# A change to a kernel

A Trainium2 kernel in raw Bass. Each change is traced through the code before it is run; then its result is given, and at the end why.

## The inputs

From the reference program:

~~~python
D_MODEL = 1024
BATCH = 1
SEQ = 512
DEPTH = 2
N_MEM = 256
HEAD_DIM = 64
ROPE_DIM = HEAD_DIM // 4
ROPE_THETA = 500000.0
RMS_EPS = 1e-6
N_TOK_HEADS = 12
N_MEM_HEADS = 4
MIX_WIDTH = (N_TOK_HEADS + N_MEM_HEADS) * HEAD_DIM
MEM_Q = N_MEM_HEADS * HEAD_DIM
D_FF = ((8 * D_MODEL // 3 + 255) // 256) * 256
Q_BLOCK = 128
DSA_KV_RANK = 128
DSA_NOPE = HEAD_DIM - ROPE_DIM
IDX_HEADS = 8
IDX_DIM = 64
DSA_TOPK_MAX = 256
DSA_COLS = [N_TOK_HEADS * HEAD_DIM, DSA_KV_RANK, ROPE_DIM,
            IDX_HEADS * IDX_DIM, IDX_DIM, IDX_HEADS, MEM_Q]
NSA_GROUPS = 2
NSA_HPG = N_TOK_HEADS // NSA_GROUPS
CMP_LEN = 32
CMP_STRIDE = 16
CMP_HIDDEN = 128
SLC_LEN = 64
SLC_TOP_MAX = 16
WIN = 512
NSA_Q_BLOCK = 64
FORCE_SCORE = 1e9
NSA_KV = NSA_GROUPS * HEAD_DIM
NSA_COLS = [N_TOK_HEADS * HEAD_DIM, NSA_KV, NSA_KV, NSA_KV, NSA_KV, NSA_KV, NSA_KV,
            N_TOK_HEADS * 3, MEM_Q]
N_A = (DEPTH + 1) // 2
N_B = DEPTH // 2
N_MIXERS = 2
N_GLA_LAYERS = (DEPTH + 1) // 2
def setup_inputs(seed=0):
    out = dict(first_inputs(seed))
    for name, value in second_inputs(seed + 1).items():
        if name != "x":
            out[name + "_2"] = value
    return out
def setup_inputs(seed=0):
    import zlib
    import numpy as np
    out = dict(_drawn_inputs(seed))
    spreads = {}
    factors = {'mem_norm': 8.0,
     'dsa_ckv_norm': 4.453,
     'nsa_cmp_pos_k': 64.0,
     'gla_b_gate_up_2': 8.0,
     'swa_sinks_2': 8.0,
     'ffn_norm': 3.913,
     'nsa_cmp_pos_v': 5.606,
     'nsa_cmp_k_w1': 4.038,
     'nsa_cmp_k_w2': 3.84}
    for name, (base, spread) in spreads.items():
        noise = np.random.default_rng([zlib.crc32(name.encode()), seed]).standard_normal(out[name].shape)
        drawn = base * np.exp(spread * noise) if base else spread * noise
        out[name] = __import__('jax').numpy.asarray(drawn.astype(out[name].dtype))
    for name, factor in factors.items():
        out[name] = (out[name] * factor).astype(out[name].dtype)
    return out
~~~

## The kernel

This version passes the check below. Parts that the changes do not touch are left out, as marked.

~~~python
from collections import namedtuple
from contextlib import ExitStack
import numpy as np
import concourse.bass as bass
from concourse import mybir
F32 = mybir.dt.float32
F32R = mybir.dt.float32r
BF16 = mybir.dt.bfloat16
I32 = mybir.dt.int32
ALU = mybir.AluOpType
ACT = mybir.ActivationFunctionType
AX = mybir.AxisListType
P = 128
SEQ, D, N_MEM, DEPTH = 512, 1024, 256, 2
KT = D // P
TT = SEQ // P
HD, ROPE = 64, 16
TOK_HEADS, MEM_HEADS = 12, 4
# ... lines 19 to 23 left out
CMP_PAIRS = 16
# ... lines 25 to 30 left out
SCALE = HD ** -0.5
# ... lines 32 to 83 left out
JOB, CHUNK, SMALL = {}, {}, {}
_chunks = _small = 0
for _name, _c in JOBS:
    CHUNK[_name], SMALL[_name] = _chunks, _small
# ... lines 88 to 142 left out
    for n, (kind, pairs, pair) in enumerate(passes):
# ... lines 144 to 170 left out
def program(nc, A):
    with ExitStack() as ctx:
# ... lines 173 to 212 left out
        with ExitStack() as s:
            q1 = sb("q1", [P, 6, SEQ], where=s)
            qmem1 = sb("qmem1", [P, 2, SEQ], where=s)
            k_nsa = [sb(f"k_nsa_{part}", [P, 4, SEQ], F32R, s) for part in ("hi", "lo")]
            v_nsa = sb("v_nsa", [P, TT, 4, HD + 1], where=s)
            gates = sb("gates", [P, TT, 3 * TOK_HEADS], where=s)
# ... lines 219 to 227 left out
            nsa_mask = sb("nsa_mask", [P, SEQ], BF16, s)
# ... lines 229 to 239 left out
            q_nsa = sb("q_nsa", [P, TOK_HEADS, SEQ], F32R, s)
# ... lines 241 to 295 left out
        diag = sb("diag", [P, SEQ])
# ... lines 297 to 305 left out
        masks_b = sb("masks_b", [P, 2 * P + TT * 32], BF16)
# ... lines 307 to 322 left out
        root, inv_root = rinv[:, 0:TT], oscale[:, 0:TT]
# ... lines 324 to 327 left out
        bank = [ctx.enter_context(nc.psum_tensor(f"bank{b}", [P, SEQ], F32)) for b in range(8)]
        score_bank, probT_bank, o_bank = bank[2:4] + bank[0:2], bank[4:6], bank[6:8]
        def output_place(kind, u, g):
            return o_bank[g // TT % 2][:, HD * (u % TT):HD * (u % TT + 1)]
        def group_sums(n):
            return o_bank[n // TT % 2][:, 0:TT * (HD + 1)].rearrange("p (a n) -> p a n", a=TT)
        def in_group(t, unit):
# ... lines 335 to 341 stand in the diff
        rstd_late = spare
        x_root_bank, gate_bank = bank[5], bank[2:5] + bank[6:7]
        def concat_of(n):
            return (cat_hi, cat_lo) if n < 2 else (h_hi, h_lo)
        def state_bank(n):
            return bank[2 + n % 4][:, 0:2 * P]
# ... lines 348 to 385 left out
        cmp_turned, cmp_moved, cmp_valued, cmp_inverted, cmp_out = (sem("cmp_" + n) for n in ("turned", "moved", "valued", "inverted", "out"))
        gated_made, gated_added = sem("gated_made"), sem("gated_added")
        q_rounded, q_split, k_rounded, k_split = sem("q_rounded"), sem("q_split"), sem("k_rounded"), sem("k_split")
        scores_ready, max_ready, probs_ready = sem("scores_ready"), sem("max_ready"), sem("probs_ready")
# ... lines 390 to 412 left out
        def wait_evacuated(eng, name, later=0):
            n = JOB[name]
            eng.wait_ge(evacuated[n % 2], n // 2 + 1 + later)
        def wait_product(eng, name, later=0):
            chunks = dict(JOBS)[name]
            if chunks:
                eng.wait_ge(chunks_used, CHUNK[name] + chunks + later)
            else:
                eng.wait_ge(small_done, SMALL[name] + 1)
        def of(name):
            return bank[OWN[name] if name in OWN else JOB[name] % 2]
# ... lines 424 to 485 left out
        def _(pool):
# ... lines 487 to 490 left out
            def rests(t, end):
                while t < end and t % RING:
                    rest(t)
                    t += 1
                loops = (end - t) // RING
                if loops:
                    with pool.Fori(0, loops) as i:
                        for u in range(RING):
                            rest(t + u, RING, i)
                for t in range(t + loops * RING, end):
                    rest(t)
# ... lines 502 to 515 left out
            def compressed_queries_scaled(p):
                pool.wait_ge(roped, 8 + p)
                nc.gpsimd.tensor_tensor(q1[:, p, :], q1[:, p, :], rstd_nsa[:, :], ALU.mult).then_inc(q1_scaled, 1)
            def add_gated(k):
# ... lines 520 to 523 left out
                pool.wait_ge(cmp_out, head + 1)
                pool.wait_ge(gated_made, k + 1)
                for b in range(2):
                    if b:
                        pool.wait_ge(gated_added, 2 * k + 1)
                    nc.gpsimd.tensor_tensor(out, out, src[:, :, b, :], ALU.add).then_inc(gated_added, 1)
# ... lines 530 to 534 left out
            def add_sink(kind, pair, u, i):
                head, four = heads_before(kind, u), slice(slot_of(kind, u), slot_of(kind, u) + TT)
                pool.wait_ge(sink_ready, head + 1 + 2 * i)
                nc.gpsimd.tensor_tensor(oscale[:, four], psum_p[:, four], sinkexp[:, four], ALU.add).then_inc(sum_ready, 1)
# ... lines 539 to 552 left out
            def norms(start, names):
                for name in names:
                    end = CHUNK[FIRST[name]] + AHEAD
                    rests(start, end)
# ... lines 557 to 559 left out
            def index_scores(qt, between):
# ... lines 561 to 565 left out
                for h in range(IDX_HEADS):
# ... lines 567 to 572 left out
                    nc.gpsimd.tensor_tensor(tile, tile, weighed[c % 2][:, 0:n], ALU.add).then_inc(idx_added, 1)
            rests(0, 7)
            pool.wait_ge(roped, 5)
            rests(7, 8)
# ... lines 577 to 579 left out
            rests(8, 9)
# ... lines 581 to 584 left out
            end = CHUNK["wo0.0"] + AHEAD
            rests(start, end - 1)
            pool.wait_ge(q_split, 2)
            memory_queries_scaled(0, qmem0, rstd_dsa)
            for l in range(DEPTH):
                memory_scaled(l)
# ... lines 591 to 599 stand in the diff
                add_gated(k)
            start = norms(end, ["mlppre0", "mixpre1"])
            end = CHUNK["mix1.0"] + AHEAD
            rests(start, end - 1)
            def first_pair_then_all(at):
                pool.wait_ge(q_split, 26)
                attention_begin(at)
                rests(end - 1, end)
# ... lines 608 to 610 left out
            rests(start, N_CHUNKS)
        @block.tensor
        def _(pe):
# ... lines 614 to 625 left out
            def filler(n, out):
                for _ in range(n):
                    nc.tensor.matmul(out[:, 0:3 * P], ident_b[:, :], masks_b[:, :], start=True, stop=True)
# ... lines 629 to 662 left out
            def column_tile(name, hs=(h_hi, h_lo), n=SEQ, last=True, norm=None, gla=False):
                t = CHUNK[name]
                bank_free(JOB[name])
                chunk_ready(t)
                for k in range(0 if norm else KT):
                    if gla:
                        pe.wait_ge(go_split, k + 1)
                    r = three(of(name)[:, 0:n], slot(t, k), (hs[0][:, k, :], hs[1][:, k, :]), k == 0, last and k == KT - 1)
                if norm:
                    r = after_post(of(name)[:, :], t, norm) if norm in AFTER_ADD else after_norm(of(name)[:, 0:n], t, hs, norm)
                if last:
                    r.then_inc(chunks_used, 1)
            def token_tiles(name, chunks, tiles, hs=(h_hi, h_lo)):
                t = CHUNK[name]
# ... lines 677 to 716 left out
            def inverse_roots(job, n=SEQ):
# ... lines 718 to 720 left out
                spread(of(job), inv_root, n // P).then_inc(small_done, 1)
# ... lines 722 to 734 left out
            def inverse_late(name):
                pe.wait_ge(inverse_ready, INVERSES.index(f"inv.{name}") + 1)
                spread(x_root_bank if name == "x" else late_inverse_bank, mean_sq if name == "mixpre0" else inv_root).then_inc(late_inverse, 1)
# ... lines 738 to 742 left out
            def index_scores(qt):
                for h in range(IDX_HEADS):
# ... lines 745 to 747 left out
                    elif n >= 14:
# ... lines 749 to 752 left out
            def group_scores(unit):
                rows, l, pair = slice(HD * (unit.head % 2), HD * (unit.head % 2) + HD), int(unit.kind == "mem1"), unit.head // 2
                queries, out = slice(unit.qt * P, (unit.qt + 1) * P), score_bank[unit.n % 4]
# ... lines 756 to 758 left out
                if unit.kind.startswith("mem"):
                    pe.wait_ge(mem_scaled, l + 1)
                    pe.wait_ge(mem_q_scaled, 2 * l + pair + 1)
                    nc.tensor.matmul(out[:, 0:n], (qmem0, qmem1)[l][rows, pair, queries], k_mem[rows, l, pair, :],
# ... lines 763 to 779 left out
            def group_values(units):
                if units[0].n >= 8:
                    pe.wait_ge(o_done, units[0].n - 2)
                for place, unit in enumerate(units):
                    pe.wait_ge(probT_ready[unit.n % 2], unit.n // 2 + 2)
                    weights, kts = in_group(probT_groups, unit), key_tiles(unit.kind, unit.qt)
                    for n, kt in enumerate(kts):
                        if unit.kind == "dsa":
                            v = dsa_v[:, kt, :]
                        elif unit.kind == "nsa":
# ... lines 790 to 808 left out
            def compressed_scores(p):
                out = score_bank[p % 2]
                pe.wait_ge(q1_scaled, p + 1)
                if p >= 2:
                    pe.wait_ge(cmp_shifted, p - 1)
                of_blocks = masks_b[:, 2 * P:3 * P].rearrange("p (a c) -> p a c", a=TT).unsqueeze(2).to_broadcast([P, TT, 2, 32])
                nc.tensor.matmul(out[:, 0:2 * P], ident_b[:, :], of_blocks, start=True, stop=False)
                for a in range(TT):
                    r = nc.tensor.matmul(out[:, 64 * a:64 * a + 64], q1[:, p, a * P:(a + 1) * P], k_cmp[:, p // 3, :], start=False, stop=a == TT - 1)
                r.then_inc(cmp_scored, 1)
            def compressed_transposes(p):
                pe.wait_ge(cmp_weighed, p + 1)
                if p >= 2:
                    pe.wait_ge(cmp_moved, p - 1)
                for hh in range(2):
                    part = slice(hh * P, (hh + 1) * P)
                    r = nc.tensor.transpose(probT_bank[p % 2][:, part], prob[:, p % 2, part], ident[:, :])
# ... lines 826 to 843 stand in the diff
                        compressed_transposes(p + 1)
                    if p == pairs - 1:
                        begin(0)
                    compressed_values(p)
                begin(1)
            def scores(kind, pair, u, i):
# ... lines 850 to 852 left out
                out = score_bank[bank_of(kind, u)]
# ... lines 854 to 883 left out
            def attention_begin(at, banks_free):
# ... lines 885 to 888 left out
                filler(2, o_bank[1])
# ... lines 890 to 901 left out
            def concat(n, prefix, kind, units, follow, hs):
                o_tok, t = output_of(kind), CHUNK[follow]
# ... lines 904 to 923 left out
            def up(prefix, tiles, norm):
                n0, t0 = JOB[f"{prefix}.0"], CHUNK[f"{prefix}.0"]
# ... lines 926 to 932 left out
                if norm:
                    column_tile(f"{prefix}.0", norm=norm)
# ... lines 935 to 939 left out
            def up_late(prefix, tiles, norm):
                n0, t0 = JOB[f"{prefix}.0"], CHUNK[f"{prefix}.0"]
# ... lines 942 to 960 left out
            def down(prefix, hi, lo, tiles, per_tile, step, before):
                n0, t0 = JOB[f"{prefix}.0"], CHUNK[f"{prefix}.0"]
# ... lines 963 to 978 left out
            def memory_keys(l, j):
                pe.wait_ge(mem_rest if l else mem_split, KT)
                column_tile(f"mk{l}.{j}", (mem_hi[l], mem_lo[l]), N_MEM)
            def around(name, middle):
                t = CHUNK[name]
                bank_free(JOB[name])
                chunk_ready(t)
                for k in range(KT):
                    if k in middle:
                        middle[k]()
                    r = three(of(name)[:, :], slot(t, k), (h_hi[:, k, :], h_lo[:, k, :]), k == 0, k == KT - 1)
                r.then_inc(chunks_used, 1)
# ... lines 991 to 993 left out
            column_tile("kx", norm="attn0")
            column_tile("qidx0")
            around("qidx1", {2: lambda: sum_late("attn0")})
# ... lines 997 to 1000 left out
            around("qidx2", {3: lambda: sum_late("mem", 2)})
            turn("qidx1")
            column_tile("qidx3")
# ... lines 1004 to 1014 left out
            around("ckv", {3: scores_after_filler})
# ... lines 1016 to 1019 left out
            column_tile("qmem0.0")
# ... lines 1021 to 1036 left out
            def query_tile(j, middle={}):
                name = f"q0.{j}"
                t = CHUNK[name]
# ... lines 1040 to 1054 left out
            around("qmem0.1", {3: lambda: query_turn(5)})
# ... lines 1056 to 1065 left out
            for l in range(DEPTH):
                if l == 1:
# ... lines 1068 to 1075 left out
                    column_tile("ks", norm="attn1")
                    sum_late("attn1")
                    column_tile("kc")
                    inverse_late("attn1")
                    column_tile("vc")
                    column_tile("kw")
                    column_tile("q1.0")
                    rope("ks")
                    column_tile("q1.1")
                    hidden(0, "cmp_hk")
                    rope("kw")
                    column_tile("q1.2")
                    hidden(1, "cmp_hv")
                    column_tile("q1.3")
                    bank_free(JOB["cmp_k"])
                    wait_evacuated(pe, "cmp_hk")
                    nc.tensor.matmul(of("cmp_k")[:, 0:2 * N_CMP], cmp_w2k[:, :], cmp_hk[:, :], start=True, stop=True).then_inc(small_done, 1)
                    bank_free(JOB["cmp_v"])
                    wait_evacuated(pe, "cmp_hv")
                    for g in range(2):
                        r = nc.tensor.matmul(of("cmp_v")[:, g * HD:(g + 1) * HD], cmp_hv[:, g, :, :].rearrange("p a c -> p (a c)"),
# ... lines 1097 to 1099 left out
                    column_tile("q1.4")
                    rope("q1.1")
                    column_tile("q1.5")
                    rope("q1.2")
                    token_tiles("vsw.a", 0, (0, 1))
                    rope("q1.3")
                    token_tiles("vsw.b", 2, (2, 3))
                    rope("q1.4")
                    column_tile("gates")
# ... lines 1109 to 1117 stand in the diff
                        if half == 0:
                            pe.wait_ge(cmp_shifted, TOK_HEADS // 2)
                            pe.wait_ge(q_split, 24)
                        else:
# ... lines 1122 to 1129 stand in the diff
                    attention_by_groups(1)
                concat(l, f"cat{l}", f"mem{l}", UNIT0[f"mem{l}"] + 16, f"wo{l}.0", (cat_hi, cat_lo))
                for j in range(1, KT):
                    column_tile(f"wo{l}.{j}", (cat_hi, cat_lo))
                up_late(f"up{l}", 2 * FT, f"ffn{l}")
                down(f"down{l}", act_hi, act_lo, FT, 3, 4, FT * l)
            column_tile("glr", norm="mixpre0")
# ... lines 1137 to 1142 left out
            t = CHUNK["gk0"]
# ... lines 1144 to 1150 left out
            column_tile("gk1")
# ... lines 1152 to 1157 left out
            around("gq0", {4: lambda: gate_logits(1)})
            around("gq1", {4: lambda: gate_logits(2)})
            around("gk2", {4: lambda: gate_logits(3)})
            for name in GLA_QK[5:]:
                column_tile(name)
# ... lines 1163 to 1217 left out
            for stage, h in GLA_STAGES:
                if stage == "gate" and h == 5:
                    around("gg5", {4: lambda: gla_states(3)})
                elif stage == "gate":
                    column_tile(f"gg{h}")
                elif stage == "keys":
                    gla_keys(h)
                elif stage == "states" and h < 3:
                    gla_states(h)
                elif stage == "outputs":
                    gla_outputs(h)
                elif stage == "turn":
                    gla_turn(h)
            for l in range(DEPTH):
                if l == 1:
                    column_tile("sk", norm="mixpre1")
                    column_tile("sv")
                    t = CHUNK["sq0"]
# ... lines 1236 to 1244 left out
                    to_tokens("sv", diag)
                    for j in range(1, KT):
                        column_tile(f"sq{j}")
# ... lines 1248 to 1255 left out
                for j in range(l, KT):
                    column_tile(f"mix{l}.{j}", (h_hi, h_lo) if l else (gla_hi, gla_lo), gla=not l and not j)
# ... lines 1258 to 1267 left out
        def _(act):
# ... lines 1269 to 1278 left out
            def product(name, c=None):
                n = dict(JOBS)[name]
                if n:
                    split_ahead(CHUNK[name] + n - 1)
                wait_product(act, name)
            def move(name, out, src=None, func=ACT.Copy, **how):
                product(name)
                nc.scalar.activation(out, of(name)[:, 0:SEQ] if src is None else src, func, **how).then_inc(evacuated[JOB[name] % 2], 1)
# ... lines 1287 to 1291 left out
            def deviation(job, n=SEQ, scale=1.0):
                if job[4:] in ROOTED:
                    wait_evacuated(act, job)
                    nc.scalar.activation(root[:, :], inv_root[:, :], ACT.Sqrt).then_inc(root_ready, 1)
# ... lines 1296 to 1359 left out
            def group_exponentials(unit):
# ... lines 1361 to 1365 left out
                nc.scalar.activation(weights, score_bank[unit.n % 4][:, 0:weights.shape[1]], ACT.Exp, bias=nmax[:, s4:s4 + 1],
# ... lines 1367 to 1387 left out
            def compressed_exponentials(p):
# ... lines 1389 to 1391 left out
                by_heads = prob[:, p % 2, 0:2 * P].rearrange("p (h a c) -> p a h c", h=2, a=TT)
                nc.scalar.activation(by_heads, c_shift[:, p % 2, :, :].rearrange("p (a h) c -> p a h c", h=2), ACT.Exp,
                                     scale=-1.0).then_inc(cmp_weighed, 1)
            def compressed_move(p):
                act.wait_ge(cmp_turned, p + 1)
# ... lines 1397 to 1403 stand in the diff
                compressed_move(0)
                for p in range(pairs - 1):
# ... lines 1406 to 1411 stand in the diff
                g, s4 = UNIT0[kind] + pair * per + u, slot_of(kind, u)
                act.wait_ge(max_ready, g + 1 + per * i)
                act.wait_ge(transposed, g + 1 + per * i)
                n = P * len(key_tiles(kind, qt))
                nc.scalar.activation(prob[:, g % 2, 0:n], score_bank[bank_of(kind, u)][:, 0:n], ACT.Exp, bias=nmax[:, s4:s4 + 1],
                                     scale=-1.0, accum_out=psum_p[:, s4:s4 + 1]).then_inc(probs_ready, 1)
                if u % TT == TT - 1:
                    four = slice(s4 - TT + 1, s4 + 1)
                    act.wait_ge(sink_shifted, heads_before(kind, u) + 1 + 2 * i)
                    nc.scalar.activation(sinkexp[:, four], sink_shift[:, four], ACT.Exp).then_inc(sink_ready, 1)
# ... lines 1422 to 1457 left out
            def up_gated(l):
                t0 = CHUNK[f"up{l}.0"]
# ... lines 1460 to 1469 left out
            def up_relu(l, half):
                t0, n0 = CHUNK[f"mup{l}{half}.0"], JOB[f"mup{l}{half}.0"]
# ... lines 1472 to 1481 left out
            def down(prefix, per_tile, step, name, src):
                t0, n0 = CHUNK[f"{prefix}.0"], JOB[f"{prefix}.0"]
# ... lines 1484 to 1570 left out
            index_logits(2, {0: lambda: split_to(9), 3: memory_keys_then_split, 4: ckv_root,
                             6: lambda: move_now("qmem0.0", qmem0[:, 0, :], scale=SCALE)})
# ... lines 1573 to 1599 left out
            def round_rotated0(j):
                act.wait_ge(q_turned, j + 1)
                round_queries("dsa", j, of(f"q0.{j}"), scale=SCALE)
            for j in range(5):
                split_ahead(CHUNK[f"q0.{j}"])
            for j in range(2):
                round_rotated0(j)
            split_ahead(CHUNK["q0.5"])
            for j in range(2, 5):
                round_rotated0(j)
            split_ahead(CHUNK["qmem0.1"])
            call(ACT.Exp)
            round_rotated0(5)
            move("qmem0.1", qmem0[:, 1, :], scale=SCALE)
            attention_by_groups(0)
            for l in range(DEPTH):
                if l == 1:
# ... lines 1617 to 1622 left out
                    move("ks", k_raw[:, 0, :])
                    root_late("attn1")
                    for name in ("kc", "vc"):
                        split_ahead(CHUNK[name])
                    def round_rotated(j):
                        act.wait_ge(roped, 8 + j)
                        round_queries("nsa", j, q1r[:, j % 2, :])
                    move("kw", k_raw[:, 1, :])
                    move("q1.0", q1[:, 0, :], scale=SCALE)
                    move("q1.1", q1[:, 1, :], scale=SCALE)
                    act.wait_ge(roped, 6)
                    round_keys(k_raw[:, 0, :], k_nsa[0][:, 0:2, :])
                    move("cmp_hk", cmp_hk[:, :], of("cmp_hk")[:, 0:2 * N_CMP], ACT.Gelu_apprx_tanh)
                    move("q1.2", q1[:, 2, :], scale=SCALE)
# ... lines 1637 to 1639 left out
                    move("cmp_hv", cmp_hv[:, :, :, 0:N_CMP], hidden.unsqueeze(2).to_broadcast([P, 2, TT, N_CMP]), ACT.Gelu_apprx_tanh)
                    move("q1.3", q1[:, 3, :], scale=SCALE)
                    product("cmp_k")
                    for hh in range(2):
                        rows = slice(HD * hh, HD * hh + HD)
                        r = nc.scalar.activation(k_cmp[rows, :, 32 * hh:32 * hh + N_CMP],
                                                 of("cmp_k")[rows, 0:2 * N_CMP].rearrange("p (g c) -> p g c", g=2), ACT.Copy)
                    r.then_inc(evacuated[JOB["cmp_k"] % 2], 1)
                    product("cmp_v")
                    for a in range(TT):
                        rows = slice(32 * a, 32 * a + 32)
                        r = nc.scalar.activation(v_cmp[rows, :, a * HD:(a + 1) * HD],
                                                 of("cmp_v")[rows, 0:2 * HD].rearrange("p (g n) -> p g n", g=2), ACT.Copy)
                    r.then_inc(evacuated[JOB["cmp_v"] % 2], 1)
                    for j in range(4, 6):
                        move(f"q1.{j}", q1[:, j, :], scale=SCALE)
                        round_rotated(j - 4)
                    act.wait_ge(inverse_ready, INVERSES.index("inv.attn1") + 1)
                    def values(name, first):
                        product(name)
                        for n in range(2):
                            src = of(name)[:, n * 2 * P:(n + 1) * 2 * P].rearrange("p (b n) -> p b n", b=4)
                            r = nc.scalar.activation(v_nsa[:, first + n, :, 0:HD], src, ACT.Identity, scale=inv_root[:, first + n:first + n + 1])
                        r.then_inc(evacuated[JOB[name] % 2], 1)
                    values("vsw.a", 0)
# ... lines 1665 to 1680 stand in the diff
                    split_ahead(CHUNK[f"wo{l}.{j}"])
                    wait_evacuated(act, f"wo{l}.{j}")
                    nc.scalar.activation(h_hi[:, j, :], x[:, j, :], ACT.Identity, scale=col(f"ffn{l}", j)).then_inc(gain_rounded, 1)
                    square(j, f"ffn{l}", x[:, j, :])
                root_late(f"ffn{l}")
# ... lines 1686 to 1689 left out
            move("glr", glr[:, :])
            split_ahead(CHUNK["gk0"])
            act.wait_ge(mean_made, 1)
            nc.scalar.activation(rinv[:, 0:2 * TT], oscale[:, 0:2 * TT], ACT.Sqrt, bias=eps[:, 0:1]).then_inc(root_ready, 1)
            def gate_exponentials(h):
# ... lines 1695 to 1699 left out
                nc.scalar.activation(g_ab[:, :], g_ab[:, :], ACT.Exp, scale=-1.0).then_inc(act_step, 1)
# ... lines 1701 to 1704 left out
                nc.scalar.activation(g_exp[:, :], g_cum[:, :], ACT.Exp, scale=1.0 / GATE_NORM).then_inc(g_exped, 1)
                nc.scalar.activation(g_inv[:, :], g_cum[:, :], ACT.Exp, scale=-1.0 / GATE_NORM).then_inc(g_exped, 1)
                act.wait_ge(g_diffed, h + 1)
                nc.scalar.activation(g_end[:, :], g_end[:, :], ACT.Exp, scale=1.0 / GATE_NORM).then_inc(g_exped, 1)
# ... lines 1709 to 1715 left out
            for name in GLA_QK:
                if name[1] == "k":
                    move(name, gk[:, int(name[2]), :])
                else:
                    move(name, gq[:, int(name[2]), :, 0, :], by_chunk(of(name)[:, :]))
# ... lines 1721 to 1729 left out
            for stage, h in GLA_STAGES:
# ... lines 1731 to 1734 left out
                elif stage == "keys":
                    name = f"gket{h}"
                    move(name, k_endT[:, h % 2, :, :], of(name)[:, :].rearrange("p (a n) -> p a n", a=TT))
                elif stage == "outputs":
# ... lines 1739 to 1749 left out
                elif stage == "split":
# ... lines 1751 to 1754 left out
            for l in range(DEPTH):
                if l == 1:
                    split_ahead(CHUNK["sk"])
                    root_late("mixpre1")
                    split_ahead(CHUNK["sv"])
                    act.wait_ge(swa_biased, 1)
                    round_keys(sk[:, :], k_swa[0])
                    split_ahead(CHUNK["sq0"])
                    move("svT", sv[:, :, :], of("svT")[:, :].rearrange("p (a n) -> p a n", a=TT))
                    for j in range(KT - 1):
                        split_ahead(CHUNK[f"sq{j}"])
                        act.wait_ge(swa_biased, j + 3)
                        round_queries("swa0", j, sq_q[:, j, :])
                    split_ahead(CHUNK[f"sq{KT - 1}"])
# ... lines 1769 to 1776 left out
                for j in range(KT):
                    split_ahead(CHUNK[f"mix{l}.{j}"])
# ... lines 1779 to 1802 left out
        def _(dve):
            steps = [0]
            def step(ins):
                steps[0] += 1
                ins.then_inc(dve_step, 1)
                dve.wait_ge(dve_step, steps[0])
            def zero_sum(name):
                nc.vector.memset(sum_tile(name)[:, :], 0.0).then_inc(sq_added, 1)
            def add_square(k, name, n=SEQ, per=0, i=0):
# ... lines 1812 to 1815 left out
                nc.vector.tensor_tensor(acc, acc, square_of(name, k, n), ALU.add).then_inc(sq_added, 1)
            def roots_on_diagonal(job, n=SEQ):
                a = n // P
                if job[4:] in ROOTED:
                    wait_product(dve, job)
                    nc.vector.tensor_tensor(inv_root[:, :], of(job)[:, 0:TT], eps_out[:, :], ALU.add).then_inc(evacuated[JOB[job] % 2], 1)
                    dve.wait_ge(root_ready, ROOTED.index(job[4:]) + 1)
                wait_evacuated(dve, job)
                nc.vector.reciprocal(inv_root[:, 0:a], root[:, 0:a]).then_inc(inverse_ready, 1)
# ... lines 1825 to 1839 left out
            def rope(name, tables=(rope_c, rope_s)):
# ... lines 1841 to 1846 left out
                if name in TURNED:
                    dve.wait_ge(turned, TURNED.index(name) + 1)
                    step(nc.vector.tensor_tensor(turned_bank(name)[:, :], turned_bank(name)[:, :], tables[1][:, :], ALU.mult))
                    nc.vector.tensor_tensor(out, t[:, 0, :], turned_bank(name)[:, :], ALU.add).then_inc(roped, 1)
# ... lines 1851 to 1857 left out
                nc.vector.tensor_tensor(out, t[:, 0, :], t[:, 1, :], ALU.add).then_inc(roped, 1)
# ... lines 1859 to 1885 left out
            def masked_minimum(src, mask, least, s4):
                dve.sem_inc(masking, 1)
                nc.vector.tensor_tensor_reduce(src, src, mask, -1.0, least, ALU.add, ALU.min, nmax[:, s4:s4 + 1]).then_inc(max_ready, 1)
# ... lines 1889 to 1904 left out
            def group_output(stream, k):
# ... lines 1906 to 1910 left out
                if kind == "nsa":
# ... lines 1912 to 1916 left out
                    nc.vector.reciprocal(rinv[:, four], oscale[:, four]).then_inc(oscale_ready, 1)
# ... lines 1918 to 1924 left out
                nc.vector.reciprocal(rinv[:, four], sums[:, :, HD]).then_inc(rinv_ready, 1)
# ... lines 1926 to 1956 left out
            def compressed_output(p):
                outs = compressed_outputs(p)
                dve.wait_ge(cmp_valued, p + 1)
                if p:
                    dve.wait_ge(cmp_out, 2 * p)
# ... lines 1962 to 1967 left out
                nc.vector.reciprocal(scales, scales).then_inc(cmp_inverted, 1)
                dve.wait_ge(cmp_inverted, 3 * p + 3)
                for hh in range(2):
                    c = (2 * p + hh) * HD
                    nc.vector.tensor_tensor(o_tok1[:, :, c:c + HD], outs[hh][:, 0:TT * HD].rearrange("p (a n) -> p a n", a=TT),
                                            c_scale[:, hh, :, :].to_broadcast([P, TT, HD]), ALU.mult).then_inc(cmp_out, 1)
            def compressed_attention(before_outputs):
                pairs = TOK_HEADS // 2
                for p in range(2):
                    compressed_maxima(p)
                before_outputs()
                for p in range(pairs):
                    if p + 2 < pairs:
                        compressed_maxima(p + 2)
                    compressed_output(p)
            def maximum(kind, pair, u, i):
# ... lines 1984 to 1994 left out
                if u % TT == TT - 1:
# ... lines 1996 to 1999 left out
                    nc.vector.tensor_scalar(sink_shift[:, four], nmax[:, four], sinks[:, bass.ds(head, 1)], None, ALU.add).then_inc(sink_shifted, 1)
            def output(kind, pair, u, i):
# ... lines 2002 to 2007 left out
                if u % TT == TT - 2:
                    dve.wait_ge(sum_ready, head + 1 + 2 * i)
                    nc.vector.reciprocal(rinv[:, four], oscale[:, four]).then_inc(rinv_ready, 1)
# ... lines 2011 to 2038 left out
            def inverse_late(name, out):
                dve.wait_ge(root_ready, ROOTED.index(name) + 1)
                nc.vector.reciprocal(inv_root, root).then_inc(inverse_ready, 1)
# ... lines 2042 to 2077 left out
            def down(prefix, per_tile, step_, name, dst, add):
# ... lines 2079 to 2082 left out
                with dve.Fori(0, KT // step_) as i:
                    for j in range(step_):
# ... lines 2085 to 2097 left out
                        if name == "final":
                            dve.wait_ge(gained_sq_done, j + 1 + step_ * i)
                            dve.wait_ge(gained_sq_added, j + 2 + step_ * i)
                            nc.vector.tensor_tensor(spare[:, :], spare[:, :], tmp[:, j % 2, :], ALU.add).then_inc(gained_sq_added, 1)
# ... lines 2102 to 2115 left out
            nc.vector.tensor_copy(masks_b[:, :], masks[:, :]).then_inc(consts_made, 1)
# ... lines 2117 to 2121 left out
            step(nc.vector.tensor_scalar(eps_x[:, :], late_sum_bank[:, 0:TT], EPS, EPS, ALU.add, ALU.mult))
            nc.vector.reciprocal(inv_root, root).then_inc(inverse_ready, 1)
# ... lines 2124 to 2133 left out
            def index_sums():
                tile = score[0][:, :]
                for h in range(IDX_HEADS):
                    dve.wait_ge(idx_relu, h + 1)
                    step(nc.vector.scalar_tensor_tensor(tile, index_bank(h)[:, 0:2 * P], widx[:, 1, h:h + 1], tile, ALU.mult, ALU.add))
# ... lines 2139 to 2144 left out
            nc.vector.reciprocal(rstd_mcol[:, :], root[:, 0:2]).then_inc(inverse_ready, 1)
# ... lines 2146 to 2151 left out
            def ckv_inverse():
                wait_evacuated(dve, "ckvsum")
                nc.vector.reciprocal(inv_root, root).then_inc(inverse_ready, 1)
# ... lines 2155 to 2169 left out
            def rest_of_rotated(j):
                dve.wait_ge(q_rounded, 2 * j + 2)
                for part, hi, lo in both_heads("dsa", j, of(f"q0.{j}")):
                    nc.vector.scalar_tensor_tensor(lo, part, SCALE, hi.bitcast(F32), ALU.mult, ALU.subtract).then_inc(q_split, 1)
# ... lines 2174 to 2187 left out
            for l in range(DEPTH):
                if l == 1:
# ... lines 2190 to 2193 left out
                    def windows(name, c):
                        wait_evacuated(dve, name)
                        for g in range(2):
                            rows = slice(HD * g, HD * g + HD)
                            for half in range(2):
# ... lines 2199 to 2202 left out
                                nc.vector.tensor_tensor(out, win, pos, ALU.add).then_inc(cmp_built, 1)
# ... lines 2204 to 2217 left out
                        rope(name)
                        rest_of_both(1 + 4 * w, k_raw[:, w, :], k_nsa[0][:, 2 * w:2 * w + 2, :], k_nsa[1][:, 2 * w:2 * w + 2, :])
                    for j in range(6):
                        rope(f"q1.{j}")
                        if j:
# ... lines 2223 to 2236 stand in the diff
                    nc.vector.tensor_tensor(both_gains[:, :], cols[:, of_final], cols[:, of_next], ALU.mult)
                    nc.vector.tensor_scalar(nsinks[:, :], sinks[:, :], -1.0, None, ALU.mult)
                concat(f"cat{l}", l)
                zero_sum(f"ffn{l}")
                for j in range(KT):
                    name = f"wo{l}.{j}"
                    wait_product(dve, name)
                    nc.vector.tensor_tensor(x[:, j, :], x[:, j, :], of(name)[:, :], ALU.add).then_inc(evacuated[JOB[name] % 2], 1)
# ... lines 2245 to 2259 left out
            def gla_gate(h):
                dve.wait_ge(g_absed, h + 1)
                nc.vector.tensor_scalar(g_la[:, :], gate_bank[h][:, :], col(f"gla_b{h}"), 0.0, ALU.add, ALU.min).then_inc(g_cummed, 1)
# ... lines 2263 to 2271 left out
                nc.vector.tensor_tensor_scan(g_cum[:, :], g_reset[:, :], g_la[:, :], 0.0, ALU.mult, ALU.add).then_inc(g_cummed, 1)
# ... lines 2273 to 2294 left out
            def gla_states(h):
                for n in range(N_CHUNK - 1):
                    done = (N_CHUNK - 1) * h + n
                    dve.wait_ge(gds_ready, done + 1)
                    if n:
                        dve.wait_ge(state_made, done)
                        ins = nc.vector.scalar_tensor_tensor(state[:, h % 2, n, :], state[:, h % 2, n - 1, :], decay[:, h, n:n + 1], state_bank(n),
                                                             ALU.mult, ALU.add)
# ... lines 2303 to 2305 left out
            def gla_scale(h):
                dve.wait_ge(go_rooted, h + 1)
                nc.vector.reciprocal(inv_root, root).then_inc(go_inverted, 1)
# ... lines 2309 to 2311 left out
                for j in range(2):
                    nc.vector.tensor_tensor(by_values(tmp[:, j, :]), by_values(go_bank[j][:, :]),
                                            inv_root[:, 2 * j:2 * j + 2].unsqueeze(2).to_broadcast([P, 2, 2 * P]), ALU.mult).then_inc(go_scaled, 1)
# ... lines 2315 to 2330 left out
            for stage, h in GLA_STAGES:
                if stage == "gate":
                    gate_normed_by_root(h)
                elif stage == "keys":
                    gla_scores(h)
                elif stage == "states":
                    gla_states(h)
                elif stage == "scale":
                    gla_scale(h)
                elif stage == "turn":
                    gla_norm(h)
                elif stage == "split":
                    gla_split(h)
            for l in range(DEPTH):
                if l == 1:
# ... lines 2346 to 2349 left out
                    def biased(n, out, bias, *scale):
                        nc.vector.tensor_scalar(out, out, bias, *(scale or [None]), *([ALU.add] + [ALU.mult] * len(scale))).then_inc(swa_biased, 1)
# ... lines 2352 to 2394 left out
                def add_normed(name):
# ... lines 2396 to 2405 left out
                    def added(k):
                        dve.wait_ge(m_scaled, KT * b + POST_ORDER.index(k) + 1)
                        nc.vector.tensor_tensor(x[:, k, :], x[:, k, :], scaled_bank(k), ALU.add).then_inc(x_added, 1)
# ... lines 2409 to 2419 left out
                for half in range(2):
                    up_relu(l, half)
                    if half:
                        wait_product(dve, f"sum.mlppre{l}")
                        nc.vector.tensor_scalar(mean_sq[:, :], of(f"sum.mlppre{l}")[:, 0:TT], EPS, None, ALU.add).then_inc(
# ... lines 2425 to 2446 left out
def weight_stream(v):
# ... lines 2448 to 2455 left out
    for l in range(DEPTH):
        if l == 1:
            w = v["nsa_w_in"][0]
            q, kc, vc, ks, vs, kw, vw, gates, q_mem = np.split(w, np.cumsum([768] + [128] * 6 + [36]).tolist(), 1)
# ... lines 2460 to 2501 left out
def lay_out(v):
# ... lines 2503 to 2512 left out
    pairs = lambda a: a.reshape(CMP_PAIRS, P, -1).transpose(1, 0, 2)
# ... lines 2514 to 2541 left out
~~~

## The check

Each version is built for the chip and then run in the instruction-level simulator with its race detector on. The run must end, and the outputs must be finite and agree with the reference within bounds. A version can fail by a data race, a semaphore race, a deadlock, NaN or inf, wrong values, a read of memory that it has not written, or a refusal by the build. The simulator fills memory that was never written with NaN and refuses most reads of bytes that still belong to an earlier tile. The race detector takes semaphore waits and drains, with what follows from them, as order. Queue order serves between TensorE's matmuls and transposes, except in the row-tile case below; on another engine it does not order a compute instruction's write after an earlier compute instruction's read, whatever the distance. It also counts as data races, when nothing orders them, two engines on one PSUM bank and 32-partition quadrant, reads included; two matmuls from different row tiles of one tiling mode into one bank and quadrant; and two Pool instructions in which different Q7 cores both read or both write the same 16 partitions, the cores being counted from each operand's start partition. A wait on an engine's compute instruction covers its earlier compute instructions. Most reads of SBUF or PSUM bytes last written under another tensor's name are refused, padding included.

## Change 1, to the kernel above

~~~diff
--- before.py
+++ after.py
@@ -335,7 +335,7 @@
             start = 10 * P * (unit.n // TT % 2)
             return t[:, start + unit.columns.start:start + unit.columns.stop]
         def compressed_outputs(p):
-            return o_bank if p % 2 else score_bank[2:4]
+            return score_bank[2:4] if p in (2, 4) else o_bank
         def index_bank(n):
             return bank[2 + n % 6]
         late_sum_bank, late_inverse_bank = bank[6], bank[7]
@@ -591,9 +591,12 @@
             rests(end - 1, end)
             start = end
             end = CHUNK["wo1.0"] + AHEAD
+            for pairs, chunk in (((0, 1, 2), "gates"), ((3,), "qmem1.0"), ((4,), "wo1.0"), ((5,), "wo1.1")):
+                rests(start, CHUNK[chunk] + 1)
+                start = CHUNK[chunk] + 1
+                for p in pairs:
+                    compressed_queries_scaled(p)
             rests(start, end - 1)
-            for p in range(TOK_HEADS // 2):
-                compressed_queries_scaled(p)
             memory_queries_scaled(1, qmem1, rstd_nsa)
             rests(end - 1, end)
             for k in range(len(groups_of("nsa"))):
@@ -826,18 +829,18 @@
                 r.then_inc(cmp_turned, 1)
             def compressed_values(p):
                 pe.wait_ge(cmp_moved, p + 1)
-                if p >= 2:
-                    pe.wait_ge(cmp_out, 2 * (p - 1))
+                if p == 2:
+                    for name in ("gatesT", "qmem1.1"):
+                        wait_evacuated(pe, name)
+                elif p:
+                    pe.wait_ge(cmp_out, 2 * max(p - 1, 1))
                 for hh in range(2):
                     out = compressed_outputs(p)[hh][:, 0:TT * HD + TT]
                     r = nc.tensor.matmul(out, probT[:, p % 2, hh * P:(hh + 1) * P], v_cmp[:, p // 3, :], start=True, stop=True)
                 r.then_inc(cmp_valued, 1)
             def compressed_attention(begin):
                 pairs = TOK_HEADS // 2
-                for p in range(2):
-                    compressed_scores(p)
-                compressed_transposes(0)
-                for p in range(pairs):
+                for p in range(1, pairs):
                     if p + 2 < pairs:
                         compressed_scores(p + 2)
                     if p + 1 < pairs:
@@ -1109,9 +1112,19 @@
                     rope("q1.5")
                     column_tile("qmem1.0")
                     to_tokens("gates", diag)
-                    column_tile("qmem1.1")
+                    for name in ("cmp_k", "cmp_v"):
+                        wait_evacuated(pe, name)
                     pe.wait_ge(roped, len(ROPES))
-                    for name in ("cmp_k", "cmp_v", "vsw.a", "vsw.b"):
+                    for p in range(2):
+                        compressed_scores(p)
+                    def first_pair_turned():
+                        compressed_transposes(0)
+                        compressed_scores(2)
+                    def first_pair_valued():
+                        compressed_transposes(1)
+                        compressed_values(0)
+                    around("qmem1.1", {3: first_pair_turned, 6: first_pair_valued})
+                    for name in ("vsw.a", "vsw.b"):
                         wait_evacuated(pe, name)
                     pe.wait_ge(k_split, 9)
                     def first_group_scores(half):
@@ -1122,8 +1135,6 @@
                             pe.wait_ge(cmp_out, TOK_HEADS - 2)
                         for unit in group(1, 0)[2 * half:2 * half + 2]:
                             group_scores(unit)
-                    for name in ("gatesT", "qmem1.1"):
-                        wait_evacuated(pe, name)
                     compressed_attention(first_group_scores)
                     pe.wait_ge(cmp_moved, TOK_HEADS // 2)
                     pe.wait_ge(cmp_out, TOK_HEADS)
@@ -1397,7 +1408,7 @@
                 if p >= 2:
                     act.wait_ge(cmp_valued, p - 1)
                 nc.scalar.activation(probT[:, p % 2, 0:2 * P], probT_bank[p % 2][:, 0:2 * P], ACT.Copy).then_inc(cmp_moved, 1)
-            def compressed_attention():
+            def compressed_attention(after_second_move):
                 pairs = TOK_HEADS // 2
                 for p in range(2):
                     compressed_exponentials(p)
@@ -1406,6 +1417,8 @@
                     if p + 2 < pairs:
                         compressed_exponentials(p + 2)
                     compressed_move(p + 1)
+                    if p == 0:
+                        after_second_move()
             def exponentials(kind, pair, u, i):
                 _, qt, br = attention_unit(kind, u)
                 per = PER_PAIR[kind]
@@ -1665,16 +1678,15 @@
                     round_rotated(2)
                     values("vsw.b", 2)
                     round_rotated(3)
-                    move("gates", diag[:, :])
+                    move("gates", diag[:, :], scale=-1.0)
                     round_rotated(4)
+                    round_rotated(5)
                     move("qmem1.0", qmem1[:, 0, :], scale=SCALE)
-                    round_rotated(5)
                     product("gatesT")
                     for a in range(TT):
-                        r = nc.scalar.activation(gates[:, a, :], of("gatesT")[:, a * P:a * P + 3 * TOK_HEADS], ACT.Sigmoid, scale=inv_root[:, a:a + 1])
+                        r = nc.scalar.activation(gates[:, a, :], of("gatesT")[:, a * P:a * P + 3 * TOK_HEADS], ACT.Exp, scale=inv_root[:, a:a + 1])
                     r.then_inc(evacuated[JOB["gatesT"] % 2], 1)
-                    move("qmem1.1", qmem1[:, 1, :], scale=SCALE)
-                    compressed_attention()
+                    compressed_attention(lambda: move("qmem1.1", qmem1[:, 1, :], scale=SCALE))
                     attention_by_groups(1)
                 concat(f"cat{l}", l)
                 for j in range(KT):
@@ -2223,14 +2235,13 @@
                             rest_of_queries("nsa", j - 1, q1r[:, (j - 1) % 2, :])
                     rest_of_queries("nsa", 5, q1r[:, 5 % 2, :])
                     wait_product(dve, "cmp_v")
-                    step(nc.vector.memset(nsa_mask[:, 0:SEQ - P], 0.0))
-                    step(nc.vector.tensor_copy(nsa_mask[:, SEQ - P:SEQ], masks_b[:, P:2 * P]))
                     dve.wait_ge(roped, len(ROPES))
-                    def gates_inverted():
+                    def gates_and_mask():
                         wait_evacuated(dve, "gatesT")
-                        step(nc.vector.tensor_scalar(gates[:, :, :], gates[:, :, :], 1e-30, None, ALU.max))
-                        step(nc.vector.reciprocal(gates[:, :, :], gates[:, :, :]))
-                    compressed_attention(gates_inverted)
+                        step(nc.vector.tensor_scalar(gates[:, :, :], gates[:, :, :], 1.0, 1e30, ALU.add, ALU.min))
+                        step(nc.vector.memset(nsa_mask[:, 0:SEQ - P], 0.0))
+                        step(nc.vector.tensor_copy(nsa_mask[:, SEQ - P:SEQ], masks_b[:, P:2 * P]))
+                    compressed_attention(gates_and_mask)
                     attention_by_groups(1)
                 if l == 0:
                     of_final, of_next = (slice(GAINS.index(n) * KT, (GAINS.index(n) + 1) * KT) for n in ("final", "mixpre0"))
~~~

### Trace

1. Inventory, in diff order.
 - `compressed_outputs`: pairs 2 and 4 use `score_bank[2:4]`, which is banks 0 and 1. Pairs 0, 1, 3, 5 use `o_bank`, banks 6 and 7.
 - Pool: the six `compressed_queries_scaled` calls are interleaved with `rests` at chunks gates, qmem1.0, wo1.0, wo1.1 (`q1`, `q1_scaled`).
 - PE `compressed_values`: p=2 waits for the gatesT and qmem1.1 evacuations; other p>0 wait on `cmp_out`. The loop now starts at p=1.
 - PE layer 1: scores 0 and 1 come before qmem1.1. Turn 0 and scores 2 sit at k=3, turn 1 and values 0 at k=6.
 - ACT: the qmem1.1 move sits after the second compressed move. Gates are negated into `diag`, then `ACT.Exp`. `round_rotated(5)` precedes the qmem1.0 move.
 - DVE: `gates` gets add 1, min 1e30 in place of max and reciprocal. The `nsa_mask` writes move behind it.

2. Does each pair still run exactly once on PE? Before the loop: scores 0, 1, turn 0, scores 2, turn 1, values 0. Loop p=1: scores 3, turn 2, values 1. p=2: scores 4, turn 3, values 2. p=3: scores 5, turn 4, values 3. p=4: turn 5, values 4. p=5: begin(0), values 5, then begin(1). The sequence equals the old one, so `cmp_scored`, `cmp_turned` and `cmp_valued` keep their meaning.

3. Output banks, by pair.
 - Pair 0 writes banks 6 and 7.
 - Pair 1 writes the same banks after `cmp_out` >= 2*max(0,1)=2; DVE increments `cmp_out` once per hh, so both reads of pair 0 are over.
 - Pair 2 writes banks 0 and 1 after both evacuations.
 - Pair 3 needs 4, so pair 1 is read out.
 - Pair 4 needs 6, so pair 2 is read out.
 - Pair 5 needs 8, so pair 3 is read out.
 - begin(1) scores into banks 0 and 1 after `cmp_out` >= `TOK_HEADS - 2` = 10, so pair 4 is finished. Group values come after 12.

 No reuse lacks its wait.

4. Can values 0 hit the open qmem1.1 accumulation? The job bank is `bank[JOB[name] % 2]`, 0 or 1. The inserted work writes banks 2, 3 (scores), 4, 5 (turns) and 6, 7 (values). A `start=True` clears bits only in its own bank, as the Trainium skill's PSUM page states, so the partial sum in bank 0 or 1 survives.

5. Are banks 2 to 7 free that early? Rotations in `turned_bank` are consumed by DVE before `roped` rises, and PE still waits `roped, len(ROPES)` before scores 0. `late_sum_bank` (6) and `late_inverse_bank` (7) carried attn1. ACT and DVE turn the sum into the inverse before PE's spread, and values 0 lies behind `q1_scaled`, whose Pool op reads `rstd_nsa`. The `rstd_nsa` writer is left out. Pool's only data wait was `roped, 8 + p` before too, and the order bank 7 → `rstd_nsa` → scaled queries → scores → values 0 holds if `roped` covers that writer.

6. Operands of the early work. `k_cmp` and `v_cmp` come from the last activations of cmp_k and cmp_v; the new loop waits both evacuations before scores 0. `masks_b` and the identities are constants. The vsw.a and vsw.b waits move later but still precede every group score and value, and nothing in the early work reads `v_nsa`. `k_split, 9` also still precedes the group scores.

7. ACT and PE cycle? ACT runs exponentials 0, 1, move 0, exponentials 2, move 1, then the qmem1.1 move.
 - Move 0 needs turn 0 at k=3, which needs `cmp_weighed` >= 1.
 - Exponentials 2 need DVE maxima 2, hence scores 2, issued at k=3 after `q1_scaled` >= 3 and `cmp_shifted` >= 1.
 - Move 1 needs turn 1 at k=6, behind `cmp_weighed` >= 2.
 - Values 0 needs `cmp_moved` >= 1.
 - PE finishes k=7 and increments `chunks_used`; ACT then moves qmem1.1.
 - Values 1 needs `cmp_moved` 2 and `cmp_out` 2; values 2 needs the qmem1.1 evacuation, already reachable.

 No edge points backward.

8. DVE on the same path: maxima 0 and 1, then `wait_evacuated(dve, "gatesT")`, which ACT posts before its compressed work. Then maxima 2 and output 0, maxima 3 and output 1. Scores 3 is issued in PE's loop trip 1 before values 1, so maxima 3 is fed. The slot waits in the left-out lines keep the same pair order.

9. Chunk splitting: does PE starve for qmem1.1's weights? ACT's `move("qmem1.0")` calls `split_ahead`, which runs ahead. Pool's rest of qmem1.1 comes after scaling 0 to 3, which needs `roped` 8 to 11. `roped` 11 is rope q1.3, which PE issues after vsw.a; those chunks are rested, since the pause comes only after gates. DVE's rest of queries 0 to 2 needs ACT roundings that precede the gates move. Rests of wo1.0 and wo1.1 gate only scalings 4 and 5, used by scores 4 and 5 in loop trips 2 and 3. By then ACT has reached `product("qmem1.1")`. The old Pool rested through `end - 1` before any scaling, which is a stricter demand as long as AHEAD is at least 3.

10. If AHEAD were 2, `rests(start, end - 1)` would have start above end and a negative `loops`. AHEAD's value is left out. Startup runs `rests(0, 7)` and `rests(7, 8)`, which suggests a larger value.

11. `round_rotated(5)` before the qmem1.0 move: it waits `roped` 13. PE issues rope q1.5 before qmem1.0, and DVE needs only round 3 and rest 3 for that `q1r` slot. PE's qmem1.0 chunk was split by the earlier vsw.b product. Evacuation order stays gates, qmem1.0, gatesT, qmem1.1, so the `evacuated` counts hold.

12. Gate values: `diag` holds -g, turned and scaled by `inv_root`, giving exp(-g·r). Adding 1 gives 1/sigmoid, capped at 1e30. The old form was 1/max(sigmoid, 1e-30), the same number. Overflow would take a logit below about -88; no listed factor scales the layer-1 gate input or weights. `Copy` with a float scale is already used for `q1`. Both immediates of `tensor_scalar` are legal on fp32 SBUF.

13. Is `inv_root`, an alias of `oscale[:, 0:TT]`, overwritten before ACT reads it? DVE's compressed outputs come after `wait_evacuated(dve, "gatesT")`, which closes that question even if `c_scale` shares the storage.

14. `nsa_mask` is now written after maxima 1. The first group scores wait `cmp_shifted` >= 6, and maxima 5 is issued after the mask steps, so any PE reader is covered as well. DVE readers follow behind `step` waits.

15. In-place scaling of `q1[:, p, :]`: raw readers are rope p, finished at `roped` 8+p, the same wait as before. `memory_queries_scaled(1, ...)` needs the later qmem1.1 move, which depends on no Pool work after scaling 5.

16. Weighing: no fault was found. The riskiest new access is values 0 into banks 6 and 7 inside the qmem1.1 tile, with pair 1 reusing those banks; `pe.wait_ge(cmp_out, 2 * max(p - 1, 1))` closes it. Residual doubt lies in the left-out AHEAD, `rstd_nsa` writer and SBUF aliases. The forecast is a pass.

Verdict before the run: it passes the check (chance of passing: 83 in 100).

### Result

The version passed the check. It also gave the right result on a Trainium2 chip.

## Why change 1 passed

A near version failed with a data race:

~~~text
PsumBankConflict: PSUM bank conflict (core 0): PE WRITE(bank0) and the earlier DVE READ(bank0) both use PSUM bank 0, partitions 0-31, and nothing orders them: the earlier instruction is DVE instruction #616 and engine PE is only synchronized with DVE instructions through #615.
[cut]
~~~

From that version to this one:

~~~diff
--- before.py
+++ after.py
@@ -336,5 +336,5 @@
             return t[:, start + unit.columns.start:start + unit.columns.stop]
         def compressed_outputs(p):
-            return score_bank[2:4] if p % 2 else o_bank
+            return score_bank[2:4] if p in (2, 4) else o_bank
         def index_bank(n):
             return bank[2 + n % 6]
@@ -830,6 +830,9 @@
             def compressed_values(p):
                 pe.wait_ge(cmp_moved, p + 1)
-                if p >= 2:
-                    pe.wait_ge(cmp_out, 2 * (p - 1))
+                if p == 2:
+                    for name in ("gatesT", "qmem1.1"):
+                        wait_evacuated(pe, name)
+                elif p:
+                    pe.wait_ge(cmp_out, 2 * max(p - 1, 1))
                 for hh in range(2):
                     out = compressed_outputs(p)[hh][:, 0:TT * HD + TT]
@@ -1133,6 +1136,4 @@
                         for unit in group(1, 0)[2 * half:2 * half + 2]:
                             group_scores(unit)
-                    for name in ("gatesT", "qmem1.1"):
-                        wait_evacuated(pe, name)
                     compressed_attention(first_group_scores)
                     pe.wait_ge(cmp_moved, TOK_HEADS // 2)
~~~

The tight place is the handover of banks 0 and 1 from the compressed outputs to the first group scores. `begin(1)` follows `compressed_values(5)` and writes `score_bank[2:4]`, banks 0 and 1, after `pe.wait_ge(cmp_out, TOK_HEADS - 2)`, that is 10. DVE raises `cmp_out` twice per pair, so 10 covers pairs 0 to 4, not pair 5. `return score_bank[2:4] if p in (2, 4) else o_bank` keeps pair 5 in banks 6 and 7; the last compressed user of banks 0 and 1 is pair 4.

The near version had `if p % 2`, which put pair 5 in banks 0 and 1. The message fits: a PE write to bank 0, with PE synchronized through DVE #615 and the read being #616. It names no code line; likely #615 is pair 4's last product and #616 pair 5's first read of its output. In the kernel before the change, the opposite parity gave pair 5 `o_bank`.

With pairs 0 and 1 now both in `o_bank`, `2 * max(p - 1, 1)` makes pair 1 wait for 2. Pairs 3, 4 and 5 wait for 4, 6 and 8. Pair 2 waits for the two evacuations instead.

The deciding rule is the PSUM page's: two engines on one bank and quadrant must be ordered. The message reports the same rule.

The trace in hindsight. The forecast was right. Step 3 decided it: it walked the pairs through their banks and set `begin(1)`'s wait of 10 against pair 4, the exact place where the near version broke. Step 16 named values 0 into banks 6 and 7, with pair 1 reusing them, as the riskiest access; the near run failed at bank 0 instead, a handover already closed in step 3. Steps 5, 9 and 10 rested on left-out lines: the `rstd_nsa` writer, the chunk splitting, and AHEAD. The pass settles for the simulator that these gave no race or deadlock; the chip run gave the right result.

To carry over. When outputs are redistributed over PSUM banks that a later stage takes over, recount which output is the last in each bank and compare it with the number the later stage's wait demands. A swapped parity can leave an unchanged wait one pair short.
